# A change to a kernel

A Trainium2 kernel in raw Bass. Each change is traced through the code before it is run; then its result is given, and at the end why.

## The inputs

From the reference program:

~~~python
D_MODEL = 2048
BATCH = 1
SEQ = 256
DEPTH = 1
GRID_W = 64
WIN_H = 8
WIN_W = 16
Q_BLOCK = 128
HEAD_DIM = 128
NA_WIDTH = D_MODEL // 2
NA_HEADS = NA_WIDTH // HEAD_DIM
SSM_WIDTH = D_MODEL // 4
SSM_CH = 16
SSM_GROUPS = SSM_WIDTH // SSM_CH
SSM_STATE = 64
MEM_WIDTH = D_MODEL // 4
MEM_HEADS = 4
MEM_HEAD_DIM = MEM_WIDTH // MEM_HEADS
N_MEM = 256
MIX_WIDTH = NA_WIDTH + SSM_WIDTH + MEM_WIDTH
IN_WIDTH = 3 * NA_WIDTH + SSM_WIDTH + MEM_WIDTH
D_FF = 4 * D_MODEL
EPS = 1e-6
DT_MIN = 1e-3
DT_MAX = 1e-1
LAM_RE_MAX = -1e-4
_first_inputs = first_inputs
_narrow_inputs = first_inputs
HEAD_DIM_2 = 64
GROUP_HEADS = 8
GROUP_WIDTH = GROUP_HEADS * HEAD_DIM_2
N_GROUPS = 4
MIX_WIDTH_2 = N_GROUPS * GROUP_WIDTH
D_FF_2 = 4 * D_MODEL
NEG_INF = -1e30
BIG = 1e9
MLA_Q_RANK = 384
MLA_KV_RANK = 128
MLA_NOPE = 64
MLA_ROPE = 32
MLA_V = HEAD_DIM_2
ROPE_THETA = 10000.0
NSA_KV_HEADS = 2
NSA_KV_WIDTH = NSA_KV_HEADS * HEAD_DIM_2
NSA_CMP_LEN = 32
NSA_CMP_STRIDE = 16
NSA_TOP_N = 8
def setup_inputs(seed=0):
    out = dict(first_inputs(seed))
    for name, value in second_inputs(seed + 1).items():
        if name != "x":
            out[name + "_2"] = value
    return out
def setup_inputs(seed=0):
    import zlib
    import numpy as np
    out = dict(_drawn_inputs(seed))
    spreads = {}
    factors = {'ssm_lam_re': 64.0,
     'b_glu': 3.181,
     'mla_q_norm_2': 8.0,
     'mla_kv_norm_2': 3.906,
     'fox_b_f_2': 23.344,
     'nsa_cmp_pos_2': 3.379,
     'swa_sinks_2': 8.0,
     'ssm_b_re': 3.49,
     'ssm_b_im': 3.377,
     'ssm_c_re': 3.415,
     'ssm_c_im': 3.537}
    for name, (base, spread) in spreads.items():
        noise = np.random.default_rng([zlib.crc32(name.encode()), seed]).standard_normal(out[name].shape)
        drawn = base * np.exp(spread * noise) if base else spread * noise
        out[name] = __import__('jax').numpy.asarray(drawn.astype(out[name].dtype))
    for name, factor in factors.items():
        out[name] = (out[name] * factor).astype(out[name].dtype)
    return out
~~~

## The kernel

This version passes the check below. Parts that the changes do not touch are left out, as marked.

~~~python
import concourse.bass as bass
from concourse import mybir
from contextlib import ExitStack
import numpy as np
S = 256
P = 128
TT = S // P
D = 2048
KT = D // P
DFF = 4 * D
FT = DFF // P
EPS = 1e-6
NEG = -1e30
GRID_W, WIN_H, WIN_W = 64, 8, 16
# ... lines 15 to 18 left out
GROUPS, CH, ST = 32, 16, 64
# ... lines 20 to 38 left out
GCOL = {}
for _n, _w in GAINS:
    GCOL[_n] = sum(w for n, w in GAINS if n in GCOL)
NG = sum(w for _, w in GAINS)
# ... lines 43 to 62 left out
def constants():
# ... lines 64 to 68 left out
    cq, cs = q % GRID_W, np.clip(q % GRID_W - WIN_W // 2, 0, GRID_W - WIN_W)
# ... lines 70 to 98 left out
    def did(self, ins, *name):
        ins.then_inc(self.sem, 1)
        self.n += 1
        if name:
            self.book[name] = self.n
    def own(self):
        self.eng.wait_ge(self.sem, self.n)
def program(nc, A, out, seen, book):
# ... lines 107 to 109 left out
    AX = mybir.AxisListType
    ctx = ExitStack()
    with ctx:
# ... lines 113 to 126 left out
        ident, ones, gains = place("ident", 51552, P), place("ones", 51680, S), place("gains", 51936, NG)
        rinv, st = place("rinv", 52120, 4 * S), place("small_stats", 53144, 40)
        ps = ctx.enter_context(nc.psum_tensor("ps", [P, 8, 512], f32))
# ... lines 130 to 132 left out
        xres, xn, mix = tiles(xres_t, 0, KT), tiles(xn_t, 0, KT), tiles(mix_t, 0, KT)
# ... lines 134 to 137 left out
        def gain(name, i=0):
            c = GCOL[name] + i
            return gains[:, c:c + 1]
# ... lines 141 to 171 left out
        ytok, sq_out = R(6144, TT, D), R(10240, 4, D // 2)
        diag = rinv[:, S:2 * S].rearrange("p (t q) -> p t q", t=TT)
        ssq, var, phi, epsilon, ssq_a = (st[:, 2 * i:2 * i + 2] for i in range(5))
        LEFT, RIGHT = slice(0, D // 2), slice(D // 2, D)
        spare = R(4096, KT)
        t5 = R(0, 2 * HEADS, 384)
        hot, t5mask, t5tab = (region[:, 17040 + 512 * i:17552 + 512 * i] for i in range(3))
# ... lines 179 to 185 stand in the diff
        kcmp = region[:, 10880:10880 + NCMP]
        vcmp = region[0:NCMP, 10896:11024]
# ... lines 188 to 213 left out
        pe_done, act_done, dve_done, pool_done = sem("pe_done"), sem("act_done"), sem("dve_done"), sem("pool_done")
        slot_loaded = [sem(f"slot{i}_loaded") for i in range(RING)]
        rounded = sem("rounded")
        split_ready = sem("split_ready")
        split_used = sem("split_used")
# ... lines 219 to 230 left out
        def at(*name):
            return seen[name] if seen is not None else 1
# ... lines 233 to 248 left out
        def wait_piece(eng, product, t, c):
# ... lines 250 to 253 left out
            else:
# ... lines 255 to 262 stand in the diff
            return ps[:, 4 * (1 - g % 2):4 * (1 - g % 2) + 4, :]
        def unit(qs, ks, bias, scale, v, mix_tile, base, hd, probs, probTs, nkeys=S, sink=None, gate=None,
                 extra=None, first=True, last=True):
            causal_ = isinstance(bias, list)
            return dict(qs=qs, ks=ks, bias=bias, scale=scale, v=v, mix_tile=mix_tile, base=base, hd=hd, probs=probs,
# ... lines 268 to 280 left out
        def duo(heads, q, k, scale, v, outs, biases=None, sink=False, gate=None, extra=False, nkeys=S):
# ... lines 282 to 357 left out
        PAIRS = FT // 2
        SUMMED = (2, 5, 7, 10, 12, 15, 17, 20, 22, 25, 27)
        PLAIN = tuple(r for r in range(PAIRS) if r not in SUMMED)
        SUMMED0, PLAIN0 = {"ff2_1": 0, "ff2_2": 2 * len(SUMMED)}, {"ff2_1": 0, "ff2_2": 2 * len(PLAIN)}
        BANK0 = {"ff2_1": 0, "ff2_2": 6}
        HIDDEN_OF = {"ff2_1": 0, "ff2_2": FT // 4}
        def plain_count(h, r):
            return len(PLAIN) * h + sum(q < r for q in PLAIN)
# ... lines 366 to 382 left out
        def _(sp):
# ... lines 384 to 401 left out
            def up(name, w):
                for j in range(BODY):
                    load(rows(w, 512 * (j // 4), 512, SK * (j % 4)))
                n0, k0 = SLOT0[name], SPLIT0[name]
                with sp.Fori(1, FF1_ITERS) as i:
                    for j in range(BODY):
                        sp.wait_ge(split_ready, i * (2 * BODY) + 2 * (k0 + j - RING + 1))
                        kt0 = SK * (j % 4)
                        src = w[kt0 * P:(kt0 + SK) * P, bass.ds(i * 1024 + 512 * (j // 4), 512)]
                        sp.dma_start(ring_slot(n0 + j).rearrange("p (k c) -> p k c", k=SK),
                                     src.rearrange("(k p) c -> p k c", p=P)).then_inc(slot_loaded[(n0 + j) % RING], 16)
                state["n"] = n0 + BODY * FF1_ITERS
            def down(name, w):
                for j in range(BODY):
                    load(rows(w, 0, 1024, 2 * j, 2))
                n0, k0 = SLOT0[name], SPLIT0[name]
                for lo, hi, back, c0 in ((1, FF2_ITERS // 2, 0, 0), (FF2_ITERS // 2, FF2_ITERS, DFF, 1024)):
                    with sp.Fori(lo, hi) as i:
                        for j in range(BODY):
                            sp.wait_ge(split_ready, i * (2 * BODY) + 2 * (k0 + j - RING + 1))
                            src = w[bass.ds(i * (2 * BODY * P) + (2 * P * j - back), 2 * P), c0:c0 + 1024]
                            sp.dma_start(ring_slot(n0 + j).rearrange("p (k c) -> p k c", k=2),
                                         src.rearrange("(k p) c -> p k c", p=P)).then_inc(slot_loaded[(n0 + j) % RING], 16)
                state["n"] = n0 + BODY * FF2_ITERS
            w = A["w_mem_kv"]
            sp.dma_start(ring_slot(0)[:, 0:512], w[0:P, 0:512]).then_inc(quarter_loaded, 16)
            sp.dma_start(mem_f[:, 0:2], A["memT"][:, 0:2]).then_inc(mem_first, 16)
            sp.dma_start(ring_slot(0)[:, 512:1024], w[P:2 * P, 0:512]).then_inc(half0_loaded, 16)
            sp.dma_start(mem_f[:, 2:4], A["memT"][:, 2:4]).then_inc(mem_loaded[0], 16)
            sp.dma_start(ring_slot(0)[:, SLOT // 2:SLOT].rearrange("p (k c) -> p k c", k=2), rows(w, 0, 512, 2, 2)).then_inc(slot_loaded[0], 16)
            state["n"] += 1
            for c in range(1, 4):
                sp.dma_start(mem_f[:, 4 * c:4 * c + 4], A["memT"][:, 4 * c:4 * c + 4]).then_inc(mem_loaded[c], 16)
                load(rows(w, 0, 512, SK * c))
            sp.dma_start(xres[:, :, :], A["xT"]).then_inc(x_loaded, 16)
            load(rows(w, 512, 512, 0))
            sp.dma_start(rinv[:, S:S + 96], A["ssm_p"]).then_inc(ssm_loaded, 16)
            sp.dma_start(bd, A["ssm_b"]).then_inc(ssm_loaded, 16)
            load(rows(w, 512, 512, SK))
            sp.dma_start(cd, A["ssm_c"]).then_inc(ssm_loaded, 16)
            sp.dma_start(iota, A["iota"]).then_inc(ssm_loaded, 16)
# ... lines 443 to 455 left out
            sp.wait_ge(dve_done, at("scaled", U1 - 1))
            sp.dma_start(xres[:, :, :], A["xT"]).then_inc(x_loaded, 16)
# ... lines 458 to 465 left out
            sp.wait_ge(act_done, at("mpost", "diag", 1))
            sp.dma_start(region[:, 10240:10784], A["block2"][:, 0:544]).then_inc(blk2_loaded, 16)
            sp.dma_start(region[:, 10784:10880], A["block2"][:, 1056:1152]).then_inc(blk2_loaded, 16)
            sp.dma_start(mix_t[:, 1024:1536], A["block2"][:, 544:1056]).then_inc(blk2_loaded, 16)
            sp.dma_start(mix_t[:, 3328:3584], A["cmp_w2"]).then_inc(blk2_loaded, 16)
            sp.dma_start(mix_t[:, 3584:3648], A["cmp_pos"]).then_inc(blk2_loaded, 16)
# ... lines 472 to 488 left out
            up("ff1_2", A["w_up_2"])
            down("ff2_2", A["w_down_2"])
            for t, c in OUT_ORDER:
                if (t, c) in OUT_ACT:
# ... lines 493 to 498 stand in the diff
        chunk_rounded, chunk_ready = sem("chunk_rounded"), sem("chunk_ready")
        sums_made, sums_rounded, sums_ready = sem("sums_made"), sem("sums_rounded"), sem("sums_ready")
        bank_done, quad_used = sem("bank_done"), sem("quad_used")
        HIDDEN0 = {"ff1_1": 0, "ff1_2": FT // 4}
# ... lines 503 to 510 left out
        def _(pe):
# ... lines 512 to 584 left out
            def split_group(name, form="wide", between=None):
                acc_free(name)
                for j in range(KT // SK):
# ... lines 588 to 592 left out
                    for q in range(SK):
                        kt = SK * j + q
                        if q % (SK // 2) == 0:
                            pe.wait_ge(split_ready, 2 * k + 1 + q // (SK // 2))
                        a = (wh[:, q], wl[:, q], x_high[:, kt], x_low[:, kt], kt == 0, kt == KT - 1)
                        last = wide3(acc4(name), *a) if form == "wide" else tall3(accs(name), *a)
                        if q == SK - 1:
                            last.then_inc(split_used, 1)
# ... lines 601 to 604 left out
            def turn_residual(t, a0):
                if t == 0:
                    pe.wait_ge(acc_freed, a0 + 1)
                    pe.wait_ge(dve_done, at("post2", "added", KT - 1))
# ... lines 609 to 613 left out
            def up(name, norm_name, product, scaled_by=None, between=None):
# ... lines 615 to 624 left out
                def body(i, first=False):
                    if first:
                        first_columns(product, scaled_by)
                    for j in range(BODY):
# ... lines 629 to 631 left out
                        pe.wait_ge(split_ready, i * (2 * BODY) + 2 * k + (1 if first and j < 4 else 2))
                        wh, wl = (split_slot(t, k).rearrange("p (k c) -> p k c", k=SK) for t in (wh_t, wl_t))
                        for q in range(SK):
                            kt = SK * (j % 4) + q
                            if first and j < 4 and q == SK // 2:
                                pe.wait_ge(split_ready, 2 * k + 2)
# ... lines 638 to 656 left out
                        last.then_inc(split_used, 1)
                body(0, True)
                pe.wait_ge(dve_done, at(norm_name, "factor"))
                if between is not None:
# ... lines 661 to 663 left out
                state["n"] += BODY * FF1_ITERS
            def down(name):
# ... lines 666 to 680 stand in the diff
                        for q in range(2):
                            x, c = slice(256 * q + P * t, 256 * q + P * t + P), slice(1024 * q + 512 * (b % 2), 1024 * q + 512 * (b % 2) + 512)
                            nc.tensor.matmul(o, x_high[:, x], wh[:, c], start=(r == 0 and q == 0), stop=False, skip_group_check=True)
                            nc.tensor.matmul(o, x_high[:, x], wl[:, c], start=False, stop=False, skip_group_check=True)
# ... lines 685 to 691 stand in the diff
                        x, o, d = slice(P * x, P * x + P), ps[:, bank, :], c if d is None else d
                        c, d = slice(512 * c, 512 * c + 512), slice(512 * d, 512 * d + 512)
# ... lines 694 to 702 left out
                    pe.wait_ge(split_ready, 2 * k + 1)
# ... lines 704 to 708 left out
                    pe.wait_ge(split_ready, 2 * k + 2)
                    product(1, 3, th, t13_low, 0)
# ... lines 711 to 721 stand in the diff
                for t in range(TT):
                    last = nc.tensor.matmul(ps[:, 4, t:t + 1], sq[:, 0, P * t:P * t + P], ones[:, 0:1], start=True, stop=True)
                m.did(last, name, "sum")
            def first_columns(name, scaled_by=None, bank=0, third=(1, 0), fourth=(1, 1)):
                for t in range(TT):
                    pe.wait_ge(act_done, at(name, "copied", t, 3) if scaled_by is None else at(name, "diag", t))
# ... lines 728 to 1203 left out
                right_halves(k + 3, 2, False)
                full_rows("wout2", "group")
# ... lines 1206 to 1221 stand in the diff
            def square(name, src, dst, parts=None, ready=None):
                for c in (range(src.shape[1] // 4) if parts is None else parts):
                    if ready is not None:
                        ready(c)
                    m.did(nc.scalar.activation(dst[:, 4 * c:4 * c + 4], src[:, 4 * c:4 * c + 4], ACT.Square), name, "sq", c)
# ... lines 1227 to 1247 left out
            def row_copy(name, product, t, c, squared):
                wait_piece(act, product, t, c)
                src = piece_ps(product, t, c)
                if squared:
                    m.did(nc.scalar.activation(sq_out[:, 2 + t, 512 * (c // 2):512 * (c // 2) + 512], src, ACT.Square,
                                               accum_out=parts[:, t, c:c + 1]), name, "ssq", t)
                m.did(nc.scalar.activation(ytok[:, t, 512 * c:512 * c + 512], src, ACT.Copy), name, "copied", t, c)
# ... lines 1255 to 1261 stand in the diff
                row_copy(name, product, 0, 1, True)
                row_copy(name, product, 0, 3, True)
                row_copy(name, product, 1, 1, True)
                row_root(name, 0)
                row_copy(name, product, 1, 3, True)
                row_root(name, 1)
                for t in range(TT):
                    row_scale(name, 2, t)
# ... lines 1270 to 1273 left out
            def half_rows(name, product, scale=None):
# ... lines 1275 to 1277 left out
                act.wait_ge(split_used, SPLIT0[product] + SLOTS[product])
                m.did(nc.scalar.activation(ytok[:, 1, RIGHT], half_rows_ps(product, 1, True), ACT.Copy,
                                           scale=1.0 if scale is None else scale[:, 1:2]), name, "rows_a")
            def round_slot(name, j, i=0, cols=SLOT):
                n, k = SLOT0[name] + j, SPLIT0[name] + j
                act.wait_ge(slot_loaded[n % RING], i * (16 * BODY // RING) + 16 * (n // RING + 1))
                if k >= SPLIT:
                    act.wait_ge(split_used, i * BODY + (k - SPLIT + 1))
# ... lines 1286 to 1288 left out
            def round_part(name, j, h):
                n, k = SLOT0[name] + j, SPLIT0[name] + j
                act.wait_ge(slot_loaded[n % RING], 16 * (n // RING + 1))
                if k >= SPLIT:
                    act.wait_ge(split_used, k - SPLIT + 1)
                r = slice(SLOT // 2 * h, SLOT // 2 * (h + 1))
                nc.scalar.activation(split_slot(wh_t, k)[:, r], ring_slot(n)[:, r], ACT.Copy).then_inc(rounded, 1)
            def root(name, groups, first=0):
                act.wait_ge(dve_done, at(name, "rec"))
                r = rinv[:, first * S:(first + groups) * S]
                m.did(nc.scalar.activation(r, r, ACT.Sqrt), name, "rinv")
            def acc_done(name):
                last = SLOT0[name] + SLOTS[name] - 1 if name in SLOTS else None
                if last in SPLIT_OF:
                    act.wait_ge(split_used, SPLIT_OF[last] + 1)
# ... lines 1304 to 1312 left out
            def evac_hidden(name, g, i=0):
                act.wait_ge(split_used, i * BODY + (SPLIT0[name] + 4 * (g + 1)))
# ... lines 1315 to 1320 left out
            def t5_read(chunks):
                act.wait_ge(chunk_ready, chunks)
# ... lines 1323 to 1325 left out
            def residual_row(t):
                act.wait_ge(pe_done, at("residual_turned", t))
# ... lines 1328 to 1344 stand in the diff
                        round_slot(name, j, i)
                        if first and j in (6, 7) and name == "ff1_2":
                            residual_row(j - 6)
                        if first and j in (4, 5):
                            square(norm_name, xres, spare, (2 * j - 8, 2 * j - 7))
                        if j == 0 and not first:
                            evac_hidden(name, -1, i)
                        if j == 4:
                            evac_hidden(name, 0, i)
                body(0, True)
                with act.Fori(1, FF1_ITERS) as i:
                    body(i)
            def plain(name, h, r):
                n, k, c = SLOT0[name] + PAIRS * h + r, SPLIT0[name] + plain_count(h, r), plain_count(h, r)
                if h == 0:
                    act.wait_ge(hidden_ready, HIDDEN_OF[name] + r // 2 + 1)
                act.wait_ge(split_used, SPLIT0[name] + (slot_before(c - 2, PLAIN) + 1 if c >= 2 else c - 1))
                act.wait_ge(gains_loaded, 16)
                nc.scalar.activation(pair_x[c % 2][0], pair_of(r), ACT.Copy).then_inc(chunk_rounded, 1)
                act.wait_ge(slot_loaded[n % RING], 16 * (n // RING + 1))
                for half_ in range(2):
                    w = slice(SLOT // 2 * half_, SLOT // 2 * (half_ + 1))
                    nc.scalar.activation(split_slot(wh_t, k)[:, w], ring_slot(n)[:, w], ACT.Copy).then_inc(rounded, 1)
            def summed(name, h, r):
# ... lines 1369 to 1376 left out
                else:
                    act.wait_ge(split_used, SPLIT0[name])
# ... lines 1379 to 1385 left out
                if c:
                    act.wait_ge(split_used, SPLIT0[name] + slot_before(c - 1, SUMMED) + 1)
# ... lines 1388 to 1390 left out
            def first_product(name, passes):
                act.wait_ge(split_used, SPLIT0[name] + PAIRS * (passes - 1) + SUMMED[-1] + 1)
                act.wait_ge(t5_out, 16)
                if (name, passes) == ("ff2_2", 2):
                    act.wait_ge(dve_done, at("final", "whole", 1, 1))
                m.own()
                m.did(nc.scalar.activation(home[:, 1, 512:1024], ps[:, 0, :], ACT.Copy), name, "first", passes)
            def down(name, pending, between=None, home_done=None):
                for h in range(2):
                    for r in range(PAIRS):
                        if r in SUMMED:
                            summed(name, h, r)
                        else:
# ... lines 1404 to 1415 stand in the diff
                m.did(nc.scalar.activation(ytok[:, t, 0:1024], home[:, t], ACT.Copy), name, "home", t)
                m.did(nc.scalar.activation(sq_out[:, t], home[:, t], ACT.Square, accum_out=parts[:, t, 1:2]), name, "home", t)
            def whole_square(name, t, c):
                act.wait_ge(dve_done, at(name, "copied", t, c))
                m.did(nc.scalar.activation(sq_out[:, 2 + t, 512 * (c - 2):512 * (c - 1)], ytok[:, t, 512 * c:512 * c + 512], ACT.Square,
                                           accum_out=parts[:, t, c:c + 1]), name, "ssq", t)
# ... lines 1422 to 1430 left out
            def turned1(i):
                act.wait_ge(pe_done, at("turned", i))
# ... lines 1433 to 1445 left out
            def round_half(name, j, h):
                n, k = SLOT0[name] + j, SPLIT0[name] + j
                if h == 0:
                    act.wait_ge(slot_loaded[n % RING], 16 * (n // RING + 1))
                    act.wait_ge(split_used, k - SPLIT + 1)
# ... lines 1451 to 1488 left out
            act.dma_start(gains[:, :], A["gains"]).then_inc(gains_loaded, 16)
# ... lines 1490 to 1659 left out
            act.wait_ge(split_used, SPLIT0["v1"] + 2)
# ... lines 1661 to 1691 left out
            up("ff1_1", "mlp")
            t5_write()
            down("ff2_1", lambda: evac_hidden("ff1_1", 1, FF1_ITERS - 1), lambda: t5_read(PLAIN0["ff2_1"] + plain_count(1, 12) + 1),
                 lambda t: home_row("mpost", t))
            round_slot("mla_c", 0)
            whole_square("mpost", 0, 2)
# ... lines 1698 to 1704 stand in the diff
            high_gained("attn2", "mpost", "mla_c")
            def evac2(name, dst, src):
# ... lines 1707 to 1722 left out
            act.wait_ge(dve_done, at("attn2", "rec"))
# ... lines 1724 to 1777 left out
            for (g, j), (nxt, q) in zip(WOVEN_SLOTS, AHEAD):
                ticks = TICKS[g, j]
                for c, p in enumerate(ticks):
# ... lines 1781 to 1799 left out
                    if p == FOX0 + 2:
                        m.own()
                        m.did(nc.scalar.activation(xo[:, 8:12], mix[:, 12:16], ACT.Square), "window", "sq", 1)
                        act.wait_ge(split_used, SPLIT0["fvb"] + 1)
# ... lines 1804 to 1822 left out
            round_slot("ff1_2", 0)
            row_copies("post2", "wout2")
# ... lines 1825 to 1843 stand in the diff
            MAGIC = 12582912.0
            pool.wait_ge(dve_done, at("frac"))
            pool.wait_ge(ssm_loaded, 64)
            time = iota[:, 0:S:2].unsqueeze(1).to_broadcast([P, 4, HT])
            for i in range(CHUNKS):
                col = lambda k: ssm[k][:, 4 * i:4 * i + 4].unsqueeze(2).to_broadcast([P, 4, HT])
                whole, fine = angle[i % 2]
# ... lines 1851 to 1880 left out
        def _(dve):
# ... lines 1882 to 1903 left out
            def row_copy(name, product, t, c, squared):
                wait_piece(dve, product, t, c)
                y = ytok[:, t, 512 * c:512 * c + 512]
                m.did(V.tensor_copy(y, piece_ps(product, t, c)), name, "copied", t, c)
                if squared:
# ... lines 1909 to 1930 stand in the diff
                row_copy(name, product, 0, 2, False)
                row_copy(name, product, 1, 0, False)
                row_copy(name, product, 1, 2, False)
                slot_half(after, 0, 0)
            def rows(name, product, scale=None):
# ... lines 1936 to 1939 left out
                dve.wait_ge(split_used, SPLIT0[product] + SLOTS[product])
# ... lines 1941 to 1945 left out
            def wait_bank(name, passes, b):
                if b < 3:
                    dve.wait_ge(bank_done, BANK0[name] + 3 * (passes - 1) + b + 1)
                else:
                    dve.wait_ge(split_used, SPLIT0[name] + PAIRS * passes)
            def combine(name, passes):
                dve.wait_ge(act_done, at(name, "first", passes))
                h11, h12, h21, h22 = home[:, 1, 512:1024], home[:, 1, 0:512], home[:, 0, 512:1024], home[:, 0, 0:512]
                tt(h12, h11, ps[:, 2, :], ALU.add)
                m.own()
                tt(h21, h12, ps[:, 3, :], ALU.add)
                m.own()
                tt(h22, ps[:, 1, :], h21, ALU.subtract)
                tt(h12, ps[:, 1, :], h12, ALU.subtract, name, "combined", passes)
# ... lines 1960 to 1964 left out
            def whole(name, t, c):
                b = 2 * t + c - 2
# ... lines 1967 to 1984 stand in the diff
                book["final", "whole", t, 1] = m.n
            def final_ahead(t):
                m.own()
                m.did(V.scalar_tensor_tensor(home[:, t], home[:, t], phi[:, t:t + 1], xtok[:, t, 1024:2048], ALU.mult, ALU.add))
            def final_whole(t, c):
                b = 2 * t + c - 2
                wait_bank("ff2_2", 2, b)
# ... lines 1992 to 2010 stand in the diff
                    m.did(V.scalar_tensor_tensor(xres[:, kt], cols_ps(kt, bank), gain(col, kt), xres[:, kt], ALU.mult, ALU.add), name, "added", kt)
                    if then is not None and kt:
                        then(kt - 1)
                if then is not None:
                    then(KT - 1)
# ... lines 2016 to 2065 left out
            def slot_half(name, j, h, i=0, cols=SLOT):
# ... lines 2067 to 2069 left out
                V.tensor_tensor(split_slot(wl_t, k)[:, r], ring_slot(n)[:, r], split_slot(wh_t, k)[:, r].bitcast(f32),
                                ALU.subtract).then_inc(split_ready, 1)
# ... lines 2072 to 2093 left out
            def up(name, norm_name, between=None):
                def hidden(g, i):
                    return cut(hid_f, i, 1024 * g, 2048, 1024).rearrange("p (c s) -> p c s", s=S)
                def summed(g, i):
                    h = hidden(g, i)
                    dve.wait_ge(hidden_low, i * 2 + (HIDDEN0[name] + g + 1))
                    V.tensor_tensor(h, hidden_ps(g)[:, :, 0:S], h, ALU.add).then_inc(acc_freed, 1)
                def squared(g, i):
                    h = hidden(g, i)
                    dve.wait_ge(acc_freed, i * 2 + (ACC0[name] + g + 1))
                    V.scalar_tensor_tensor(h, h, 0.0, h, ALU.max, ALU.mult).then_inc(hidden_ready, 1)
                def body(i, first=False):
                    for j in range(4 if first else 0, BODY):
                        low(name, j, i)
                        if j == 1 and not first:
                            summed(-1, i)
                            squared(-1, i)
                        if j == 4 and first:
                            summed(0, i)
                        if j == 5:
                            if not first:
                                summed(0, i)
                            squared(0, i)
                        if j == 6 and first:
                            fold(norm_name, spare)
                    if first:
                        token_factor(norm_name)
                        if between is not None:
                            between()
                body(0, True)
# ... lines 2124 to 2130 stand in the diff
                    n, k, c = SLOT0[name] + PAIRS * h + r, SPLIT0[name] + plain_count(h, r), plain_count(h, r)
                    x_high, x_low = pair_x[c % 2]
                    dve.wait_ge(chunk_rounded, PLAIN0[name] + c + 1)
                    V.tensor_tensor(x_low, pair_of(r), x_high.bitcast(f32), ALU.subtract).then_inc(chunk_ready, 1)
                    for half_ in range(2):
                        w = slice(SLOT // 2 * half_, SLOT // 2 * (half_ + 1))
                        dve.wait_ge(rounded, 2 * (SPLIT0[name] + PAIRS * h + r) + half_ + 1)
                        V.tensor_tensor(split_slot(wl_t, k)[:, w], ring_slot(n)[:, w], split_slot(wh_t, k)[:, w].bitcast(f32),
                                        ALU.subtract).then_inc(split_ready, 1)
                def sums(h, r):
# ... lines 2141 to 2150 left out
                    elif (h, r) == (0, SUMMED[1]):
                        dve.wait_ge(split_used, SPLIT0[name])
                    c = summed_count(h, r)
                    if c:
                        dve.wait_ge(split_ready, 2 * (SPLIT0[name] + slot_before(c - 1, SUMMED) + 1))
                    V.tensor_tensor(s13, x[:, 0:2], x[:, 2::-2], ALU.subtract).then_inc(sums_made, 1)
                    dve.wait_ge(slot_loaded[n % RING], 16 * (n // RING + 1))
                    V.tensor_tensor(t13, w[:, 1:3], w[:, 0].unsqueeze(1).to_broadcast([P, 2, 512]), ALU.add).then_inc(sums_made, 1)
# ... lines 2159 to 2166 left out
                def summed(h, r):
# ... lines 2168 to 2172 left out
                    V.tensor_tensor(quad_low, ring_slot(n), quad_high.bitcast(f32), ALU.subtract).then_inc(split_ready, 1)
# ... lines 2174 to 2177 left out
                    dve.wait_ge(sums_rounded, 4 * s + 4)
                    V.tensor_tensor(t2_low, sums_b[:, 0:512], th[:, 1024:1536].bitcast(f32), ALU.subtract).then_inc(split_ready, 1)
# ... lines 2180 to 2189 stand in the diff
                                keep(name, 0)
                        elif r + 1 in SUMMED[1:]:
# ... lines 2192 to 2211 left out
            def scale1(i):
# ... lines 2213 to 2215 left out
                if i >= 3:
                    dve.wait_ge(pe_done, at("turned", i - 3))
# ... lines 2218 to 2224 left out
                    ins = V.tensor_scalar(e, scores_ps(i, S), x["scale"], None, ALU.mult)
                else:
                    ins = V.scalar_tensor_tensor(e, scores_ps(i, S), x["scale"], x["bias"], ALU.mult, ALU.add)
# ... lines 2228 to 2244 left out
            def low_half(name, j, h):
# ... lines 2246 to 2248 left out
                V.tensor_tensor(split_slot(wl_t, k)[:, r], ring_slot(n)[:, r], split_slot(wh_t, k)[:, r].bitcast(f32),
                                ALU.subtract).then_inc(split_ready, 1)
# ... lines 2251 to 2264 left out
                        ins = V.scalar_tensor_tensor(by_t(prob2[:, r, a, 0:TT * n]), by_t(ps[:, 4 + a, 0:TT * n]), x["scale"],
                                                     near(h, slice(CMP_LEN - 1, S, CMP_STRIDE)), ALU.mult, ALU.add)
# ... lines 2267 to 2365 left out
            ts = lambda o, a, x, y, p, q=None: m.did(V.tensor_scalar(o, a, x, y, p, q) if q is not None else V.tensor_scalar(o, a, x, None, p))
# ... lines 2367 to 2456 left out
            for i in range(CHUNKS):
# ... lines 2458 to 2460 left out
                cs, sn = cosb[i % 2], sinb[i % 2]
# ... lines 2462 to 2557 left out
            negsink = gains[:, GCOL["sinks"]:GCOL["sinks"] + 8]
            for j in range(6, 2 * BODY):
                low("wout1", j)
            row_sums("post", "wout1", "ff1_1")
# ... lines 2562 to 2573 stand in the diff
                for j in js:
                    low(name, j, cols=SK * 384 if name == "nv" else SLOT)
            by_keys = lambda n: by_key.unsqueeze(1).to_broadcast([P, n, S])
# ... lines 2577 to 2669 left out
            for (g, j), (nxt, q) in zip(WOVEN_SLOTS, AHEAD):
                ticks = TICKS[g, j]
                for c, p in enumerate(ticks):
# ... lines 2673 to 2677 left out
                    if (g, j) == ("fk", 3):
                        dve.wait_ge(split_used, SPLIT0["fk"] + 4)
# ... lines 2680 to 2704 left out
            part_low("group", "wout2", 3)
            for j in range(6, 2 * BODY):
# ... lines 2707 to 2732 stand in the diff
    fm = lambda x: np.ascontiguousarray(x.reshape(S, KT, P).transpose(2, 1, 0))
    cols = lambda v: v.reshape(-1, P).T
# ... lines 2735 to 2743 left out
    st = lambda x: x.reshape(2 * GROUPS // 2, P).T
# ... lines 2745 to 2796 left out
~~~

## The check

Each version is built for the chip and then run in the instruction-level simulator with its race detector on. The run must end, and the outputs must be finite and agree with the reference within bounds. A version can fail by a data race, a semaphore race, a deadlock, NaN or inf, wrong values, a read of memory that it has not written, or a refusal by the build. The simulator fills memory that was never written with NaN and refuses most reads of bytes that still belong to an earlier tile.

## Change 1, to the kernel above

~~~diff
--- before.py
+++ after.py
@@ -179,7 +179,7 @@
         sq_, sk_ = R(6144, 4), region[:, 7168:7424]
         nq, nk, nv = R(7424, 4), R(8448, 4), R(9472, 2, 384)
         xtok = mix_t.rearrange("p (t f) -> p t f", t=TT)
-        parts = st[:, 10:18].rearrange("p (t c) -> p t c", t=TT)
+        parts = st[:, 10:20].rearrange("p (t c) -> p t c", t=TT)
         causal = region[:, 10240:10752]
         valid = region[:, 10752:10752 + TT * NCMP].rearrange("p (t c) -> p t c", c=NCMP)
         rturn = region[:, 10784:10880]
@@ -255,8 +255,9 @@
                 eng.wait_ge(split_used, SPLIT0[product] + SLOTS[product])
         def cols_ps(kt, bank=0):
             return ps[:, bank + kt // 2 % 4, S * (kt % 2):S * (kt % 2) + S]
-        OUT_ACT = ((0, 2), (0, 3), (1, 3))
-        OUT_ORDER = ((0, 0), (0, 1), (0, 2), (1, 0), (0, 3), (1, 1), (1, 2), (1, 3))
+        OUT_ACT = ((0, 0), (0, 3), (1, 1))
+        OUT_BOTH = (1, 3)
+        OUT_ORDER = ((0, 0), (0, 1), (0, 2), (0, 3), (1, 0), (1, 1), (1, 2), (1, 3))
         def turned_bank(t, c):
             return ps[:, 4 * t + c, :].rearrange("p (k s) -> p k s", s=P)
         def hidden_ps(g):
@@ -493,6 +494,8 @@
                     sp.wait_ge(act_done, at("final", "out", t, c))
                 else:
                     sp.wait_ge(dve_done, at("final", "out", t, c))
+                if (t, c) == OUT_BOTH:
+                    sp.wait_ge(act_done, at("final", "out_rest", t, c))
                 r = slice(P * t, P * t + P)
                 sp.dma_start(out[:, 4 * c:4 * c + 4, r], xn[:, 4 * c:4 * c + 4, r]).then_inc(out_written, 16)
             sp.wait_ge(out_written, len(OUT_ORDER) * 16)
@@ -666,15 +669,16 @@
                 k0, a0 = SPLIT0[name], ACC0[name]
                 th, t13_low, t2_low = sums_w[name]
                 sh, sl = sums_x[name]
-                def plain(h, r):
+                def plain(h, r, banks=(0, 1, 2, 3)):
                     n, k = plain_count(h, r), k0 + PAIRS * h + r
                     x_high, x_low = pair_x[n % 2]
                     wh, wl = split_slot(wh_t, k0 + n), split_slot(wl_t, k0 + n)
-                    pe.wait_ge(chunk_ready, PLAIN0[name] + n + 1)
-                    pe.wait_ge(split_ready, 2 * (k + 1))
+                    if banks[0] == 0:
+                        pe.wait_ge(chunk_ready, PLAIN0[name] + n + 1)
+                        pe.wait_ge(split_ready, 2 * (k + 1))
                     if (h, r) == (0, 0):
                         pe.wait_ge(acc_freed, a0 - 1)
-                    for b in range(4):
+                    for b in banks:
                         t, o = b // 2, ps[:, 4 + b, :]
                         if (h, r) == (1, 0):
                             pe.wait_ge(dve_done, at(name, "kept", b))
@@ -685,7 +689,8 @@
                             last = nc.tensor.matmul(o, x_low[:, x], wh[:, c], start=False, stop=True, skip_group_check=True)
                         if r == PAIRS - 1 and b < 3:
                             last.then_inc(bank_done, 1)
-                    last.then_inc(split_used, 1)
+                    if banks[-1] == 3:
+                        last.then_inc(split_used, 1)
                 def summed(h, r):
                     k, s = k0 + PAIRS * h + r, SUMMED0[name] + summed_count(h, r)
                     def product(bank, x, wh, wl, c, d=None):
@@ -711,11 +716,15 @@
                     product(3, 4, th, t13_low, 1)
                     product(2, 5, th, t2_low, 2, 0).then_inc(split_used, 1)
                 for h in range(2):
-                    for r in range(PAIRS):
+                    crossed = PAIRS - 2 if (name, h) == ("ff2_2", 1) else PAIRS
+                    for r in range(crossed):
                         if r in SUMMED:
                             summed(h, r)
                         else:
                             plain(h, r)
+                    for banks in ((0, 1, 2), (3,)):
+                        for r in range(crossed, PAIRS):
+                            plain(h, r, banks)
                 state["n"] += 2 * PAIRS
             def token_sum(name, sq):
                 pe.wait_ge(dve_done, at(name, "folded"))
@@ -1206,16 +1215,12 @@
             wout2()
             up("ff1_2", "mlp2", "post2")
             down("ff2_2")
-            pe.wait_ge(act_done, at("final", "diag", 0))
-            for kt in range(KT):
-                last = nc.tensor.matmul(turned_bank(0, kt // 4)[:, kt % 4], ytok[:, 0, P * kt:P * kt + P], diag[:, 0], start=True, stop=True)
-                if kt % 4 == 3:
-                    m.did(last, "final", "turned", 0, kt // 4)
-            for c in range(4):
-                pe.wait_ge(act_done if c % 2 else dve_done, at("final", "row", c))
-                for kt in range(4 * c, 4 * c + 4):
-                    last = nc.tensor.transpose(turned_bank(1, c)[:, kt % 4], ytok[:, 1, P * kt:P * kt + P], ident[:, :])
-                m.did(last, "final", "turned", 1, c)
+            for t in range(TT):
+                for c in range(4):
+                    pe.wait_ge(act_done if c % 2 else dve_done, at("final", "row", t, c))
+                    for kt in range(4 * c, 4 * c + 4):
+                        last = nc.tensor.transpose(turned_bank(t, c)[:, kt % 4], ytok[:, t, P * kt:P * kt + P], ident[:, :])
+                    m.did(last, "final", "turned", t, c)
         @block.scalar
         def _(act):
             m = Marks(act, act_done, book)
@@ -1255,7 +1260,7 @@
             def row_root(name, t):
                 act.wait_ge(dve_done, at(name, "rec", t))
                 v = var[:, t:t + 1]
-                m.did(nc.scalar.activation(v, v, ACT.Sqrt))
+                m.did(nc.scalar.activation(v, v, ACT.Sqrt, scale=float(D)))
                 m.own()
                 m.did(nc.scalar.activation(diag[:, t], ident[:, :], ACT.Copy, scale=v), name, "diag", t)
             def row_sums(name, product):
@@ -1328,17 +1333,27 @@
                 for half, side in enumerate((LEFT, RIGHT)):
                     src = ps[:, 4 + 2 * half:6 + 2 * half, :].rearrange("p b c -> p (b c)")
                     m.did(nc.scalar.activation(xtok[:, t, side], src, ACT.Copy), "residual_row", t)
-            def final_squares(t, cs):
-                for c in cs:
-                    act.wait_ge(chunk_ready, PLAIN0["ff2_2"] + plain_count(1, 29))
-                    act.wait_ge(dve_done, at("final", "whole", t, c))
-                    m.did(nc.scalar.activation(sq_out[:, 2 * t + c // 2, 512 * (c % 2):512 * (c % 2) + 512], ytok[:, t, 512 * c:512 * c + 512],
-                                               ACT.Square, accum_out=parts[:, t, c:c + 1]), "final", "ssq", t)
-            def final_out(t, c):
+            def final_left(t):
+                act.wait_ge(chunk_ready, PLAIN0["ff2_2"] + plain_count(1, 29))
+                act.wait_ge(dve_done, at("final", "whole", t, 1))
+                m.did(nc.scalar.activation(sq_out[:, 2 * t], ytok[:, t, 0:1024], ACT.Square, accum_out=parts[:, t, 1:2]), "final", "ssq", t)
+            def final_square(t, c):
+                act.wait_ge(dve_done, at("final", "whole", t, c))
+                m.did(nc.scalar.activation(sq_out[:, 2 * t + 1, 512 * (c - 2):512 * (c - 1)], ytok[:, t, 512 * c:512 * c + 512],
+                                           ACT.Square, accum_out=parts[:, t, c:c + 1]), "final", "ssq", t)
+            def final_root(t):
+                v = var[:, t:t + 1]
+                act.wait_ge(dve_done, at("final", "rec", t))
+                m.did(nc.scalar.activation(v, v, ACT.Sqrt, scale=float(D)), "final", "root", t)
+                m.own()
+                for c in (1, 3):
+                    y = ytok[:, t, 512 * c:512 * c + 512]
+                    m.did(nc.scalar.activation(y, y, ACT.Copy, scale=v), "final", "row", t, c)
+            def final_out(t, c, ks=range(4), mark="out"):
                 act.wait_ge(pe_done, at("final", "turned", t, c))
-                for k in range(4):
+                for k in ks:
                     m.did(nc.scalar.activation(xn[:, 4 * c + k, P * t:P * t + P], turned_bank(t, c)[:, k], ACT.Copy,
-                                               scale=gain("final", 4 * c + k)), "final", "out", t, c)
+                                               scale=gain("final", 4 * c + k)), "final", mark, t, c)
             def up(name, norm_name):
                 def body(i, first=False):
                     for j in range(4 if first else 0, BODY):
@@ -1404,12 +1419,12 @@
                             plain(name, h, r)
                         if (h, r) == (0, 0):
                             pending()
-                        if r == PAIRS - 2:
-                            first_product(name, h + 1)
                         if (h, r) == (1, PAIRS // 2) and between is not None:
                             between()
                         if (h, r) in ((1, PAIRS - 4), (1, PAIRS - 3)) and home_done is not None:
                             home_done(r - (PAIRS - 4))
+                        if r == PAIRS - 3:
+                            first_product(name, h + 1)
             def home_row(name, t):
                 act.wait_ge(dve_done, at("ff2_1", "kept", 3))
                 act.wait_ge(chunk_ready, PLAIN0["ff2_1"] + plain_count(1, 25))
@@ -1698,7 +1713,6 @@
             whole_square("mpost", 0, 3)
             row_root("mpost", 0)
             whole_square("mpost", 1, 2)
-            whole_square("mpost", 1, 3)
             row_root("mpost", 1)
             for t in range(TT):
                 row_scale("mpost", 2, t)
@@ -1825,19 +1839,17 @@
             high_gained("mlp2", "post2", "ff1_2", scaled=False)
             up("ff1_2", "mlp2")
             down("ff2_2", lambda: evac_hidden("ff1_2", 1, FF1_ITERS - 1))
-            final_squares(0, range(2))
-            final_squares(1, range(2))
-            final_squares(0, range(2, 4))
-            row_root("final", 0)
-            final_squares(1, range(2, 3))
-            act.wait_ge(dve_done, at("final", "rec", 1))
-            m.did(nc.scalar.activation(var[:, 1:2], var[:, 1:2], ACT.Sqrt), "final", "root")
-            m.own()
-            for c in (1, 3):
-                y = ytok[:, 1, 512 * c:512 * c + 512]
-                m.did(nc.scalar.activation(y, y, ACT.Copy, scale=var[:, 1:2]), "final", "row", c)
-            for t, c in OUT_ACT:
-                final_out(t, c)
+            final_left(0)
+            final_left(1)
+            final_square(0, 2)
+            final_square(0, 3)
+            final_root(0)
+            final_square(1, 2)
+            final_out(0, 0)
+            final_root(1)
+            final_out(0, 3)
+            final_out(1, 1)
+            final_out(1, 3, (2, 3), "out_rest")
         @block.gpsimd
         def _(pool):
             m = Marks(pool, pool_done, book)
@@ -1909,22 +1921,21 @@
                     m.own()
                     m.did(V.scalar_tensor_tensor(sq_out[:, t, 512 * (c // 2):512 * (c // 2) + 512], y, 1.0, y, ALU.mult, ALU.mult,
                                                  accum_out=parts[:, t, c:c + 1]))
-            def row_factor(name, t, eps=None):
+            def row_factor(name, t):
                 v = var[:, t:t + 1]
                 dve.wait_ge(act_done, at(name, "ssq", t))
                 m.own()
                 m.did(V.tensor_reduce(ssq[:, t:t + 1], parts[:, t], AX.X, ALU.add))
                 m.own()
-                m.did(V.tensor_scalar(v, ssq[:, t:t + 1], 1.0 / D, EPS if eps is None else eps[:, t:t + 1], ALU.mult, ALU.add))
-                m.own()
-                m.did(V.reciprocal(v, v), name, "rec", t)
-            def row_sums(name, product, after, eps=None):
+                m.did(V.reciprocal(v, ssq[:, t:t + 1]), name, "rec", t)
+            def row_sums(name, product, after):
+                m.did(V.memset(parts[:, :, 4], D * EPS))
                 row_copy(name, product, 0, 0, True)
                 row_copy(name, product, 0, 2, True)
                 row_copy(name, product, 1, 0, True)
-                row_factor(name, 0, eps)
+                row_factor(name, 0)
                 row_copy(name, product, 1, 2, True)
-                row_factor(name, 1, eps)
+                row_factor(name, 1)
                 slot_half(after, 0, 0)
             def row_copies(name, product, after):
                 row_copy(name, product, 0, 0, False)
@@ -1967,18 +1978,22 @@
                 wait_bank("ff2_1", 2, b)
                 m.own()
                 tt(ytok[:, t, 512 * c:512 * c + 512], home[:, t, 512 * (c - 2):512 * (c - 1)], ps[:, 4 + b, :], ALU.add, name, "copied", t, c)
-            def whole_factor(name, t, eps):
+            def last_square():
+                y = ytok[:, 1, 3 * 512:4 * 512]
+                m.own()
+                m.did(V.scalar_tensor_tensor(sq_out[:, 3, 512:1024], y, 1.0, y, ALU.mult, ALU.mult, accum_out=parts[:, 1, 3:4]))
+            def whole_factor(name, t):
                 v = var[:, t:t + 1]
                 dve.wait_ge(act_done, at(name, "ssq", t))
                 m.own()
-                m.did(V.tensor_reduce(ssq[:, t:t + 1], parts[:, t, 1:4], AX.X, ALU.add))
-                m.own()
-                m.did(V.tensor_scalar(v, ssq[:, t:t + 1], 1.0 / D, eps[:, t:t + 1], ALU.mult, ALU.add))
-                m.own()
-                m.did(V.reciprocal(v, v), name, "rec", t)
+                m.did(V.tensor_reduce(ssq[:, t:t + 1], parts[:, t, 1:5], AX.X, ALU.add))
+                m.own()
+                m.did(V.reciprocal(v, ssq[:, t:t + 1]), name, "rec", t)
             def final_left(t):
                 dve.wait_ge(chunk_rounded, PLAIN0["ff2_2"] + plain_count(1, 29))
                 dve.wait_ge(chunk_ready, PLAIN0["ff2_2"] + plain_count(1, 29))
+                if t == 0:
+                    m.did(V.memset(parts[:, :, 4], D * EPS))
                 m.own()
                 m.did(V.scalar_tensor_tensor(ytok[:, t, 0:1024], home[:, t], phi[:, t:t + 1], xtok[:, t, 0:1024], ALU.mult, ALU.add),
                       "final", "whole", t, 0)
@@ -1992,19 +2007,15 @@
                 m.own()
                 m.did(V.scalar_tensor_tensor(ytok[:, t, 512 * c:512 * c + 512], ps[:, 4 + b, :], phi[:, t:t + 1],
                                              home[:, t, 512 * (c - 2):512 * (c - 1)], ALU.mult, ALU.add), "final", "whole", t, c)
-            def final_factor(t):
-                v = var[:, t:t + 1]
-                dve.wait_ge(act_done, at("final", "ssq", t))
-                m.own()
-                m.did(V.tensor_reduce(ssq[:, t:t + 1], parts[:, t], AX.X, ALU.add))
-                m.own()
-                m.did(V.tensor_scalar(v, ssq[:, t:t + 1], 1.0 / D, EPS, ALU.mult, ALU.add))
-                m.own()
-                m.did(V.reciprocal(v, v), "final", "rec", t)
-            def final_out(t, c):
+            def final_rows(t):
+                dve.wait_ge(act_done, at("final", "root", t))
+                for c in (0, 2):
+                    y = ytok[:, t, 512 * c:512 * c + 512]
+                    m.did(V.tensor_scalar(y, y, var[:, t:t + 1], None, ALU.mult), "final", "row", t, c)
+            def final_out(t, c, n=4):
                 dve.wait_ge(pe_done, at("final", "turned", t, c))
-                g = gains[:, GCOL["final"] + 4 * c:GCOL["final"] + 4 * c + 4].unsqueeze(2).to_broadcast([P, 4, P])
-                m.did(V.tensor_tensor(xn[:, 4 * c:4 * c + 4, P * t:P * t + P], turned_bank(t, c), g, ALU.mult), "final", "out", t, c)
+                g = gains[:, GCOL["final"] + 4 * c:GCOL["final"] + 4 * c + n].unsqueeze(2).to_broadcast([P, n, P])
+                m.did(V.tensor_tensor(xn[:, 4 * c:4 * c + n, P * t:P * t + P], turned_bank(t, c)[:, 0:n], g, ALU.mult), "final", "out", t, c)
             def residual_gained(name, col, then=None, bank=0):
                 for kt in range(KT):
                     dve.wait_ge(pe_done, at(name, "column", kt | 1))
@@ -2124,7 +2135,7 @@
                 with dve.Fori(1, FF1_ITERS) as i:
                     body(i)
                 return (lambda: summed(1, FF1_ITERS - 1)), (lambda: squared(1, FF1_ITERS - 1))
-            def down(name, up_ends, home_done=None):
+            def down(name, up_ends, home_done=None, ahead=None):
                 sh, sl = sums_x[name]
                 th, t13_low, t2_low = sums_w[name]
                 def plain(h, r):
@@ -2180,10 +2191,13 @@
                 last_summed, last_squared = up_ends
                 for h in range(2):
                     for r in range(PAIRS):
-                        if r == PAIRS - 1:
-                            combine(name, h + 1)
                         if (h, r) in ((1, PAIRS - 3), (1, PAIRS - 2)) and home_done is not None:
                             home_done(r - (PAIRS - 3))
+                        if r == PAIRS - 2:
+                            combine(name, h + 1)
+                        if (h, r) == (1, PAIRS - 1) and ahead is not None:
+                            for t in range(TT):
+                                ahead(t)
                         if r == 0:
                             sums(h, SUMMED[0])
                             if h:
@@ -2562,12 +2576,14 @@
             dve.wait_ge(x_loaded, 32)
             residual_gained("post", "post", lambda t: low_gained("mlp_pre", t, "ff1_1"))
             down("ff2_1", up("ff1_1", "mlp", t5_mask))
+            ts(parts[:, :, 4], epsilon, float(D), None, ALU.mult)
             whole("mpost", 0, 2)
             whole("mpost", 0, 3)
             whole("mpost", 1, 2)
-            whole_factor("mpost", 0, epsilon)
+            whole_factor("mpost", 0)
             whole("mpost", 1, 3)
-            whole_factor("mpost", 1, epsilon)
+            last_square()
+            whole_factor("mpost", 1)
             slot_half("mla_c", 0, 0)
             residual_gained("mpost", "mlp_post", lambda t: low_gained("attn2", t, "mla_c"), 4)
             def lows(name, *js):
@@ -2707,26 +2723,19 @@
                 low("wout2", j)
             row_copies("post2", "wout2", "ff1_2")
             residual("post2", lambda t: low_gained("mlp2", t, "ff1_2"))
-            down("ff2_2", up("ff1_2", "mlp2"), final_left)
-            for t in range(TT):
-                final_ahead(t)
+            down("ff2_2", up("ff1_2", "mlp2"), final_left, final_ahead)
             final_whole(0, 2)
             final_whole(0, 3)
+            whole_factor("final", 0)
+            final_rows(0)
             final_whole(1, 2)
-            final_factor(0)
             final_whole(1, 3)
-            m.own()
-            y = ytok[:, 1, 3 * 512:4 * 512]
-            m.did(V.scalar_tensor_tensor(sq_out[:, 3, 512:1024], y, 1.0, y, ALU.mult, ALU.mult, accum_out=parts[:, 1, 3:4]))
-            final_out(0, 0)
-            final_factor(1)
-            final_out(0, 1)
-            dve.wait_ge(act_done, at("final", "root"))
-            for c in (0, 2):
-                y = ytok[:, 1, 512 * c:512 * c + 512]
-                m.did(V.tensor_scalar(y, y, var[:, 1:2], None, ALU.mult), "final", "row", c)
-            for c in range(3):
-                final_out(1, c)
+            last_square()
+            whole_factor("final", 1)
+            final_rows(1)
+            for t, c in ((0, 1), (0, 2), (1, 0), (1, 2)):
+                final_out(t, c)
+            final_out(1, 3, 2)
 def pack(inputs):
     a = {k: np.asarray(v) for k, v in inputs.items()}
     f = np.float32
~~~

### Trace

1. The diff, in order.
- `parts` widens to `st[:, 10:20]`, shape [P, 2, 5].
- `OUT_ACT`, `OUT_BOTH`, `OUT_ORDER`: which engine writes each output piece; SP adds a wait on "out_rest".
- PE `plain` takes `banks`; PE `down` splits the last two pairs of ("ff2_2", 1) into banks 4 to 6, then bank 7.
- PE final: transposes of both token tiles into banks 0-3 and 4-7.
- `row_root`: `scale=float(D)` in the square root.
- ACT: `final_left`, `final_square`, `final_root`, `final_out` with `ks`; `first_product` moves to after r = 29; one `whole_square` goes.
- DVE: `row_factor`/`whole_factor` lose a `tensor_scalar`; column 4 of `parts` holds D times epsilon; `last_square`, `final_rows`, `final_out` with `n`; `combine` moves to r = 30, `final_ahead` to (1, 31).

2. Norm arithmetic. `V.reciprocal(v, ssq[:, t:t + 1])` gives 1/(sum + D·eps); the root with scale D gives sqrt(D/(sum + D·eps)), the old factor. Who writes column 4? For "post", `V.memset(parts[:, :, 4], D * EPS)` in `row_sums`; for "mpost", `ts(parts[:, :, 4], epsilon, float(D), None, ALU.mult)`, [P, 2] on both sides; for "final", the memset at t == 0 of `final_left`. Each precedes its reduce on DVE, with `m.own()` between. The final sum runs over 1:5: column 1 from the left half, 2 and 3 from the squares, 4 from the memset. Column 0 is not in it. Closed. Columns 18 and 19 of `st` lie inside its 40; whether an unprinted name uses them is not shown.

3. mpost, t = 1. ACT no longer squares (1, 3). `last_square` reads `ytok[:, 1, 1536:2048]` after `whole("mpost", 1, 3)` and its own `m.own()`. It writes `sq_out[:, 3, 512:1024]` and `parts[:, 1, 3:4]`. Does ACT touch those bytes then? Its (1, 2) square writes `sq_out[:, 3, 0:512]` and `parts[:, 1, 2:3]`: disjoint. The "ssq", 1 mark now belongs to (1, 2), which `whole_factor("mpost", 1)` awaits. Closed.

4. `first_product` and `combine`. PAIRS is 32. ACT at (1, 29) runs `plain`, then `home_done(1)` for ff2_1, then `first_product`; so `home_row` has read `home[:, 1]` before the overwrite, and `m.own()` stands inside `first_product`. For ff2_2, ACT waits for `at("final", "whole", 1, 1)`, which DVE sets in `final_left(1)` at r = 30, before `combine` in the same trip. That `final_left` needs only chunks below pair 29, already rounded. ACT also needs split_used past pair 27; PE gets that from DVE's r = 27 trip. No cycle: ACT(29), DVE final_left(1), ACT first, DVE combine. `final_ahead` at (1, 31) begins with `m.own()` after that combine.

5. PE split of pairs 30 and 31. Trips: (30; 0,1,2), (31; 0,1,2), (30; 3), (31; 3). The chunk and weights of 30 must stay live until the third trip. Can ACT overwrite them, or starve 31? ACT's `plain(31)` waits for `slot_before(c - 2, PLAIN) + 1`, c - 2 being pair 29, whose split_used was raised before the split began. Pair 31 uses the other `pair_x`. So neither overwrite nor deadlock. bank_done gets three increments in trip two, in bank order, reaching 6 + 3 + 3 = 12; `wait_bank` wants 10, 11, 12. Bank 7 waits for split_used of all 64 pairs, reached after trip four. While DVE reads bank 4, PE writes banks 5 to 7. Each bank still gets start only at r = 0. Closed.

6. Final chain. DVE: whole (0,2), (0,3), then `whole_factor("final", 0)` waits "ssq", 0, whose last mark is ACT's `final_square(0, 3)`. ACT `final_root(0)` waits "rec", 0. DVE `final_rows(0)` waits "root", 0, then goes on to whole (1,2), which ACT `final_square(1, 2)` awaits. ACT `final_out(0, 0)` needs PE turned (0, 0), which needs only DVE row (0, 0), already issued. `final_root(1)` then follows rec 1, and `final_rows(1)` root 1. It completes.

7. In-place rows. Does DVE overwrite `ytok[:, t, 0:512]` while ACT still squares the left half? The "root" count stands after those squares in act_done, so no. ACT scaling columns 1 and 3 waits "rec", t, later than DVE's `last_square` read. PE waits per (t, c), on act_done for odd c and dve_done for even; the names match the marks. PE writes to banks 4 to 7 for t = 1 come after row (1, 0), so after every `final_whole` read of those banks. Banks 0 to 3 were last read in `combine`, earlier on DVE than row (0, 0). Closed.

8. Output pieces and banks. ACT has (0,0), (0,3), (1,1): banks 0, 3, 5. DVE has (0,1), (0,2), (1,0), (1,2): banks 1, 2, 4, 6. One engine per bank. The last piece, (1, 3), is divided: DVE `final_out(1, 3, 2)` reads `turned_bank(t, c)[:, 0:n]`, and ACT `final_out(1, 3, (2, 3), "out_rest")` reads `turned_bank(t, c)[:, k]` for k = 2, 3. `turned_bank(1, 3)` is `ps[:, 7, :]`: columns 0-255 for DVE, 256-511 for ACT, same 128 partitions. The written `xn` blocks, 12-13 and 14-15, are disjoint, and SP waits for both marks.

9. Does anything order the two readers of bank 7? Both have only `wait_ge(pe_done, at("final", "turned", 1, 3))`. ACT's preceding instruction is `final_out(1, 1)`, DVE's is `final_out(1, 2)`; neither waits for the other. PE turns (1, 3) last, so both are released by, or soon after, the same increment. The Trainium skill's PSUM page says two different engines on one bank and quadrant at once collide, ScalarE read against VectorE read included, even at disjoint columns of the bank, and that readers then mostly get wrong data. The bytes differ and both are reads, but the rule goes by bank × quadrant. The suspicion stays open: an unordered bank conflict.

10. Remaining items. `gains` slice of n = 2 broadcasts to [P, 2, P], matching `xn[:, 12:14, ...]`. `tensor_scalar` by `var[:, t:t + 1]` is SBUF with a [P, 1] scalar: legal. No printed `at(...)` use of the removed "final" "diag" remains.

11. Weighing. Arithmetic, semaphore counts, buffer lifetimes and the two moved calls close. The one fault found is that ACT and DVE read bank 7 with no order between them at the very end. A detector that compares only bytes with a write among them would let it through, which leaves real room for a pass. By the bank rule, the forecast is a race by PSUM bank conflict.

Verdict before the run: it fails with a data race (chance of passing: 45 in 100).

### Result

The version failed with a data race.

~~~text
PsumBankConflict: PSUM bank conflict (core 0): Activation READ(ps) and the earlier DVE READ(ps) both use PSUM bank 7, partitions 0-31, and nothing orders them: the earlier instruction is DVE instruction #2007 and engine Activation is only synchronized with DVE instructions through #2002.
Prior Instruction I-17130 : DVE TensorTensor wait:S[pe_done]>=240 out=[dt.float32@x_over_high_55_set+3200:[[4096, 128], [256, 2], [1, 128]]] in=[dt.float32@ps_set+3584:[[4096, 128], [1, 256]], dt.float32@gains_63_set+168:[[181, 128], [1, 2], [0, 128]]] op=AluOpType.mult  update:S[dve_done]++1
Current Instruction I-13385 : ACT Activation wait:S[pe_done]>=240 out=[dt.float32@x_over_high_55_set+3712:[[4096, 128], [1, 128]]] in=[dt.float32@ps_set+3840:[[4096, 128], [1, 128]], 0, dt.float32@gains_63_set+170:[[181, 128], [1, 1]], 0] func=ActivationFunctionType.Copy  update:S[act_done]++1
~~~

## Trying a fix

Step 9 found it: DVE #2007 is `final_out(1, 3, 2)`, reading `ps_set+3584`; ACT's "out_rest" reads `ps_set+3840`, both in bank 7 behind `pe_done` 240. #2002 is DVE's row (1, 2). A repair keeping the divided piece needs a second bank.

~~~diff
--- before.py
+++ after.py
@@ -261,4 +261,8 @@
         def turned_bank(t, c):
             return ps[:, 4 * t + c, :].rearrange("p (k s) -> p k s", s=P)
+        def turned_tile(t, c, k):
+            if (t, c) == OUT_BOTH and k >= 2:
+                return turned_bank(0, 0)[:, k]
+            return turned_bank(t, c)[:, k]
         def hidden_ps(g):
             return ps[:, 4 * (1 - g % 2):4 * (1 - g % 2) + 4, :]
@@ -1220,5 +1224,5 @@
                     pe.wait_ge(act_done if c % 2 else dve_done, at("final", "row", t, c))
                     for kt in range(4 * c, 4 * c + 4):
-                        last = nc.tensor.transpose(turned_bank(t, c)[:, kt % 4], ytok[:, t, P * kt:P * kt + P], ident[:, :])
+                        last = nc.tensor.transpose(turned_tile(t, c, kt % 4), ytok[:, t, P * kt:P * kt + P], ident[:, :])
                     m.did(last, "final", "turned", t, c)
         @block.scalar
@@ -1353,5 +1357,5 @@
                 act.wait_ge(pe_done, at("final", "turned", t, c))
                 for k in ks:
-                    m.did(nc.scalar.activation(xn[:, 4 * c + k, P * t:P * t + P], turned_bank(t, c)[:, k], ACT.Copy,
+                    m.did(nc.scalar.activation(xn[:, 4 * c + k, P * t:P * t + P], turned_tile(t, c, k), ACT.Copy,
                                                scale=gain("final", 4 * c + k)), "final", mark, t, c)
             def up(name, norm_name):
~~~

Blocks 14 and 15 now pass through bank 0, while DVE alone reads bank 7. The new risk is PE overwriting bank 0 early. ACT runs `final_out(0, 0)` before `final_root(1)`, and PE waits for row (1, 3) from that root, so those reads are finished. No later reader of bank 0 but "out_rest" remains, and no count changes. Likely to pass, unless numerical bounds hide a fault. Chance of passing: 91 in 100.

The patched version passed the check.

The run confirms that moving blocks 14 and 15 to bank 0 removes the conflict; the patched version was not run on a chip. The patch cures the fault, adds no wait and gives up no part of the change. "A repair keeping the divided piece needs a second bank" is too strong: an ACT wait for DVE's (1, 3) mark before "out_rest" would order the reads, at the cost of their overlap.

## Why change 1 failed

The deciding rule, stated by the message and by the Trainium skill's PSUM page, is per bank and 32-partition quadrant, reads against reads included. Before the change each final output bank had one reader: ACT took the whole of (1, 3) through `OUT_ACT`, and DVE took the other three pieces of token tile 1.

A chip is exposed too: the PSUM page measured ScalarE-read with VectorE-read on one bank and quadrant, even at disjoint columns, raising `PSUM_COLLISION` with mostly wrong data for the readers. That page's runs overlapped the streams; this kernel on a chip is not run.

The trace in hindsight. Steps 8 and 9 decided it. The message settles the doubt step 11 left open: the checker counts two reads at disjoint columns. One detail of step 7 is wrong: `combine` reads only banks 1 to 3, and bank 0 is last read by ACT in `first_product`; since `combine` waits for the "first" mark, the order that step 7 closes on still holds. The patched version keeps the split of pairs 30 and 31, the new norm arithmetic, the moved `combine` and the divided last piece, and passes, so the simulator bears out the other closings of steps 2 to 7. Step 2 left the use of columns 18 and 19 of `st` by unprinted names unseen. Step 4 takes PE's release of `first_product` partly from left-out lines.

To carry over. When a change divides one PSUM tile between ScalarE and VectorE, check bank and quadrant rather than bytes: two reads of disjoint columns with nothing ordering them, as when the same PE mark releases both, still need an order, separate banks or separate quadrants.
